# A change to a kernel

A Trainium2 kernel in raw Bass. Each change is traced through the code before it is run; then its result is given, and at the end why.

## The inputs

From the reference program:

~~~python
D_MODEL = 1024
BATCH = 1
SEQ = 1024
DEPTH = 2
DEC_BATCH = 8
DEC_SEQ = 8
PAST_LEN = 2048
PAGE_SIZE = 128
N_EVEN = (DEPTH + 1) // 2
N_ODD = DEPTH // 2
HALF_W = D_MODEL // 2
H_A = 4
DV_A = HALF_W // H_A
DK_A = DV_A // 2
RET_CHUNK = 128
RET_THETA = 10000.0
G_B = 4
DG_B = HALF_W // G_B
MLP_CHUNK = 128
H_C = 4
DK_C = 128
DV_C = HALF_W // H_C
HGRN_CHUNK = 64
HD_D = 64
HQ_D = HALF_W // HD_D
HKV_D = 2
WINDOW = 128
ROPE_THETA = 500000.0
ROT_DIM_D = HD_D // 4
N_MEM = 256
H_X = 4
HD_X = 128
D_FF = ((8 * D_MODEL // 3 + 255) // 256) * 256
CONV_W = 3
EPS = 1e-6
EVEN_SIZES = (H_A * DK_A, H_A * DK_A, H_A * DV_A, H_A * DV_A, G_B * DG_B, G_B * DG_B)
ODD_SIZES = (H_C * DK_C, H_C * DK_C, H_C * DV_C, H_C * DV_C, HQ_D * HD_D, HKV_D * HD_D, HKV_D * HD_D)
EVEN_OUT = H_A * DV_A + G_B * DG_B
ODD_OUT = H_C * DV_C + HQ_D * HD_D
kernel_name = 'hybrid_retention_gmlp_hgrn2_swa_step'
F32 = jnp.float32
~~~

The reference program's inputs, by name, type and shape:

~~~text
x_prompt: float32 [1, 1024, 1024]
x_sample: float32 [8, 8, 1024]
state_ret: float32 [1, 8, 4, 64, 128]
state_hgrn: float32 [1, 8, 4, 128, 128]
cache_swa_k: float32 [1, 8, 128, 2, 64]
cache_swa_v: float32 [1, 8, 128, 2, 64]
cache_mem_k: float32 [2, 8, 256, 4, 128]
cache_mem_v: float32 [2, 8, 256, 4, 128]
state_ffn_conv: float32 [2, 8, 2, 2816]
mem_prompt: float32 [1, 256, 1024]
norm_mix_g: float32 [2, 1024]
norm_mem_g: float32 [2, 1024]
norm_ffn_g: float32 [2, 1024]
ev_w_in: float32 [1, 1024, 2560]
ev_w_out: float32 [1, 1024, 1024]
ret_gn_g: float32 [1, 4, 128]
mlp_norm_g: float32 [1, 4, 128]
mlp_w_s: float32 [1, 4, 128, 128]
mlp_b_s: float32 [1, 4, 128]
od_w_in: float32 [1, 1024, 2816]
od_w_out: float32 [1, 1024, 1024]
hgrn_lb_logits: float32 [2, 512]
hgrn_onorm_g: float32 [1, 4, 128]
swa_qnorm_g: float32 [1, 64]
swa_knorm_g: float32 [1, 64]
swa_sinks: float32 [1, 8]
mem_w_q: float32 [2, 1024, 512]
mem_w_kv: float32 [2, 1024, 1024]
mem_qnorm_g: float32 [2, 128]
mem_knorm_g: float32 [2, 128]
mem_w_o: float32 [2, 512, 1024]
ffn_w_gate: float32 [2, 1024, 2816]
ffn_w_up: float32 [2, 1024, 2816]
ffn_conv_w: float32 [2, 3, 2816]
ffn_conv_b: float32 [2, 2816]
ffn_w_down: float32 [2, 2816, 1024]
~~~

## The kernel

This version passes the check below. Parts that the changes do not touch are left out, as marked.

~~~python
from contextlib import ExitStack
import numpy as np
import concourse.bass as bass
from concourse import mybir
F32 = mybir.dt.float32
F32R = mybir.dt.float32r
ALU = mybir.AluOpType
ACT = mybir.ActivationFunctionType
AX = mybir.AxisListType
P = 128
D = 1024
KT = D // P
SEQ, NB, NS = 1024, 8, 8
S = NB * NS
T = SEQ + S
NBLK = SEQ // P
HEADS = 4
DK_A = 64
FF = 2816
FT = FF // P
MEM = 256
WIN = 128
EPS = 1e-6
# ... lines 24 to 29 left out
    def __init__(self, sem):
        self.sem, self.base = sem, 0
    def at(self, n):
        return n + self.base
# ... lines 34 to 36 left out
    def __init__(self, sem):
        self.sem, self.n, self.term = sem, 0, None
    def now(self):
        return self.n if self.term is None else self.term + self.n
    def next(self):
        self.n += 1
        return self.now()
# ... lines 44 to 49 left out
    def __init__(self, buf=None, first=0, func=None, times=None, rows=None, residual=False, norm=None, rotate=None, into=None,
                 squares=False, heads=None, tiles=None):
        self.heads, self.tiles = heads, tiles
        self.buf, self.first, self.func, self.times, self.rows, self.residual = buf, first, func, times, rows, residual
        self.norm, self.rotate, self.into, self.squares = norm, rotate, into, squares
class Meanwhile:
    def __init__(self, vector, scalar):
        self.vector, self.scalar = vector, scalar
class Early:
    def __init__(self, loads, vector, scalar):
        self.loads, self.vector, self.scalar = loads, vector, scalar
class Lead:
    def __init__(self, srcs, gain=None, inv=None, spill=False, reload=None, arriving=None, summed=False):
        self.summed = summed
        self.srcs, self.gain, self.inv, self.spill, self.reload, self.arriving = srcs, gain, inv, spill, reload, arriving
# ... lines 65 to 69 left out
def _build(nc, io, ctx):
# ... lines 71 to 75 left out
    def count(name):
        if name not in counts:
            counts[name] = Count(sem(name))
        return counts[name]
    base = (nc.sbuf_base + 31) // 32 * 32
    slab = [0]
    def place(name, floats, dtype=F32, at=None):
# ... lines 83 to 88 left out
    X, _ = place("residual", KT * T)
    Hf, at = place("work_h", 2 * KT * T)
    HHf, _ = place("moving_hi", KT * T, F32R, at)
    HLf, _ = place("moving_lo", KT * T, F32R, at + KT * T)
    Rf, at = place("work_r", 13 * T)
    HIDH, _ = place("hidden_hi", PART * T, F32R, at)
    HIDL, _ = place("hidden_lo", PART * T, F32R, at + PART * T)
    MEMHI, _ = place("memory_hi", KT * MEM, F32R, at + 8 * T)
    MEMLO, _ = place("memory_lo", KT * MEM, F32R, at + 2048)
    Wf, at = place("work_w", 6 * D)
# ... lines 99 to 101 left out
    CST, _ = place("constants", 4 * T + 1408)
    COS, SIN, SPARE, MASK = CST[:, 0:T], CST[:, T:2 * T], tiled(CST[:, 2 * T:4 * T]), CST[:, 4 * T:4 * T + 1408]
    IDENT, ROT, ONES, ONES128, ONES64 = (place(n, P)[0] for n in ("ident", "rot", "ones1024", "ones128", "ones64"))
    GAIN, _ = place("gains", 3 * KT)
    COL, _ = place("columns", 64)
    SM, _ = place("small", 80)
    EPSC, _ = place("eps", 1)
    ONE, _ = place("one", 1)
    CENTER, _ = place("center", P)
    ctx.enter_context(nc.sbuf_tensor("slab", [P, slab[0]], F32))
    X, H, R = tiled(X), tiled(Hf), tiled(Rf)
    HH, HL, HIDH, HIDL = tiled(HHf), tiled(HLf), tiled(HIDH), tiled(HIDL)
    OT = X
    PS = ctx.enter_context(nc.psum_tensor("psum", [P, 8, 512], F32))
    OTf = X[:, :, :].rearrange("p a b -> p (a b)")
    PSf = PS[:, :, :].rearrange("p a b -> p (a b)")
    def view(flat, at, *dims):
        n = 1
        for d in dims:
            n *= d
        v = flat[:, at:at + n]
        if len(dims) == 2:
            v = v.rearrange("p (a b) -> p a b", b=dims[1])
        if len(dims) == 3:
            v = v.rearrange("p (a b c) -> p a b c", b=dims[1], c=dims[2])
        return v
    dve_own, pool_own = Chain(sem("dve_own")), Chain(sem("pool_own"))
    w_loaded = [count(f"w_loaded{s}") for s in range(2)]
    w_split = count("w_split")
# ... lines 131 to 133 left out
    loaded, stored, reloaded = count("loaded"), count("stored"), count("reloaded")
    stores = [0]
    def store(eng, dst, src):
        eng.dma_start(dst, src).then_inc(stored.sem, 16)
        stores[0] += 16
# ... lines 139 to 142 left out
            def _(pool):
                for z in zero:
                    nc.gpsimd.memset(z, 0.0).then_inc(cleared.sem, 1)
            @block.sync
            def _(sp):
                if zero:
                    sp.wait_ge(cleared.sem, cleared.at(len(zero)))
                for dst, src in pairs:
                    sp.dma_start(dst, src).then_inc(loaded.sem, 16)
                sp.wait_ge(loaded.sem, loaded.at(16 * len(pairs)))
# ... lines 153 to 175 left out
    def load_weights(sp, pick, chunks, then, o=0, all_split=False):
# ... lines 177 to 180 left out
        rounds(sp, chunks, body, start=1 if prefetched[0] else 0)
# ... lines 182 to 225 left out
    squared, square_used, summed, rooted = count("squared"), count("square_used"), count("summed"), count("rooted")
    hi_made, lo_made = count("hi_made"), count("lo_made")
    arrived = [count(f"x_arrived{q}") for q in range(KT // 2)]
    SQ, ACC = [R[:, 9, :], R[:, 10, :]], R[:, 11, :]
# ... lines 230 to 246 left out
    def sum_squares(pe, bank):
        for out, (b, w) in ((PS[:, 6, :], (0, 512)), (PS[:, 7, :], (512, 512)), (PS[:, bank, 448:512], (1024, 64))):
            last = pe.matmul(out, ONES[:, :], ACC[:, b:b + w], start=True, stop=True)
        last.then_inc(summed.sem, 1)
    def onto_residual(dve, c, s, o, squares):
        dve.wait_ge(tile_full.sem, tile_full.at(c + (o + 1)))
        for ps, a, m, rows in pieces(3 * s):
# ... lines 254 to 295 left out
    def moved_in(block, pick, kt, chunks, then, lead, split_on="gpsimd", loads=(), after_split=None, first=()):
# ... lines 297 to 316 left out
        def _(pool):
            if split_on == "gpsimd":
                split_weights(nc.gpsimd, kt, chunks, skip)
            split_ahead(pool, chunks, then)
            if after_split:
                after_split(pool)
        return skip
    def products(pe, src, kt, chunks, spans, paced=None, norm=False, turn=None, o=0, summed_before=False):
# ... lines 325 to 360 left out
    def project(pick, src, kt, chunks, to, spans=SPANS, then=None, lead=None, split_on="gpsimd",
                loads=(), meanwhile=None, zero=(), early=None):
# ... lines 363 to 414 left out
                def _(dve):
                    split_weights(nc.vector, kt, chunks, skip)
# ... lines 417 to 547 left out
            def _(pe):
                for b, (srcs, dsts) in enumerate(pairs):
                    for x, v in enumerate(srcs):
                        m = v.shape[1]
                        last = pe.transpose(PS[0:m, b, x * P:(x + 1) * P], v, IDENT[:, :])
                    last.then_inc(turned.sem, 1)
            @block.scalar
            def _(act):
                for b, (srcs, dsts) in enumerate(pairs):
                    act.wait_ge(turned.sem, turned.at(b + 1))
                    m = srcs[0].shape[1]
                    ps = PS[0:m, b, 0:len(srcs) * P].rearrange("p (j n) -> p j n", n=P)
                    for dst, c in dsts:
                        act.activation(dst, ps[:, :, c], ACT.Copy)
        turned.adds(len(pairs))
    def pieces(bank, spans=SPANS):
# ... lines 564 to 566 left out
    def cut(buf, tile, a, m, rows):
        v = buf[:, bass.ds(tile, 1), a:a + m].rearrange("p a b -> p (a b)")
        return v.rearrange("p (r b) -> p r b", r=rows) if rows > 1 else v
# ... lines 570 to 574 left out
        squared, summed, rooted = count("tile_squared"), count("tile_summed"), count("tile_rooted")
        meaned, centered, scaled, turned = count("tile_meaned"), count("tile_centered"), count("tile_scaled"), count("tile_center_made")
# ... lines 577 to 639 left out
                def _(pool):
                    for t in range(n_t):
                        pool.wait_ge(scaled.sem, scaled.at(t + 1))
                        nc.gpsimd.tensor_tensor(dsts[t], srcs[t], times[t], ALU.mult)
                        if beside:
                            beside[2](pool, t)
            if loads:
                @block.sync
                def _(sp):
                    for dst, src in loads:
                        sp.dma_start(dst, src).then_inc(loaded.sem, 16)
                    sp.wait_ge(loaded.sem, loaded.at(16 * len(loads)))
                    if beside:
                        beside[3](sp)
# ... lines 654 to 664 left out
            def _(pe):
                for t, x in enumerate(tiles):
                    if t >= 2:
                        pe.wait_ge(taken.sem, taken.at(t - 1))
                    for n, (a, m) in enumerate(SPANS):
                        last = pe.matmul(PS[:, 3 * (t % 2) + n, 0:m], ROT[:, :], x[:, a:a + m], start=True, stop=True)
                    last.then_inc(rotated.sem, 1)
            @block.gpsimd
            def _(pool):
                for t, x in enumerate(tiles):
                    pool.wait_ge(rotated.sem, rotated.at(t + 1))
                    nc.gpsimd.tensor_tensor(x, x, COS[:, :], ALU.mult).then_inc(cosined.sem, 1)
# ... lines 677 to 693 left out
        def _(sp):
            for dst, src in consts:
                sp.dma_start(dst, src).then_inc(loaded.sem, 16)
            for c in range(2):
                sp.dma_start(slot(WRAW[c], KT), chunk(io["ev_w_in"][:, 512:1024], KT, c)).then_inc(w_loaded[c].sem, 16)
            prefetched[0] = 2
            sp.wait_ge(loaded.sem, loaded.at(16 * len(consts)))
# ... lines 701 to 719 left out
    env.hi_made, env.summed, env.rooted = hi_made, summed, rooted
    env.sum_squares, env.roots, env.pass_of, env.w_split = sum_squares, roots, pass_of, w_split
    env.ONES = ONES
    env.COL = COL
    env.COS = COS
    env.CST = CST
    env.EPSC = EPSC
# ... lines 727 to 734 left out
    env.Hf = Hf
    env.IDENT = IDENT
    env.MASK = MASK
    env.ONES128 = ONES128
# ... lines 739 to 742 left out
    env.PS = PS
    env.PSf = PSf
    env.R = R
    env.ROT = ROT
    env.Rf = Rf
# ... lines 748 to 756 left out
    env.count = count
    env.cut = cut
    env.dve_own = dve_own
# ... lines 760 to 766 left out
    env.store = store
    env.stored = stored
    env.stores = stores
    env.tile_norm = tile_norm
    env.view = view
# ... lines 772 to 775 left out
    env.lo_made = lo_made
# ... lines 777 to 782 left out
    env.ACC = ACC
# ... lines 784 to 794 left out
    def run(stage, *args, **options):
        stage(*args, **options)
# ... lines 797 to 802 left out
def _layer0(nc, io, env, run):
    g = env
    X, H, OT, R, Rf, Hf, OTf, PS, PSf, view, count, P_ = g.X, g.H, g.OT, g.R, g.Rf, g.Hf, g.OTf, g.PS, g.PSf, g.view, g.count, P
    MASK, COS, SIN, COL, SM, IDENT = g.MASK, g.COS, g.SIN, g.COL, g.SM, g.IDENT
    dve_own = g.dve_own
# ... lines 808 to 818 left out
    INV = g.SPARE[:, 1, :]
    ws = [g.columns(w_in[:, 512 * i:512 * (i + 1)], KT, 4) for i in range(5)]
    out = g.columns(io["ev_w_out"], KT, 8)
    run(g.project, ws[1][0], HHL, KT, 4, To(OT, times=INV, rows=VA), then=ws[4], lead=Lead([X[:, k, :] for k in range(KT)], gain=0, inv=INV, arriving=True), loads=tables)
    run(g.project, ws[4][0], HHL, KT, 4, To(OT, func=ACT.Gelu, times=INV, rows=VB), then=ws[0])
    centered, squared, var, rooted, rows = (count(n) for n in ("gate_centered", "gate_squared", "gate_var", "gate_rooted", "gate_rows"))
# ... lines 825 to 851 left out
        act.activation(inv, inv, ACT.Sqrt, scale=1.0 / P, bias=g.EPSC[:, 0:1]).then_inc(rooted.sem, 1)
    run(g.project, ws[0][0], HHL, KT, 4, To(R, 0, times=INV, rotate=(g.ROT, COS, SIN, OT[:, 0, :])), then=ws[2])
    run(g.project, ws[2][0], HHL, KT, 4, To(OT, 0, func=ACT.Silu, times=INV), then=ws[3], meanwhile=Meanwhile([center_rows, scale_rows, gain_rows], root_rows))
    for c in (centered, squared, var, rooted, rows):
        c.adds(1)
    run(g.project, ws[3][0], HHL, KT, 4, To(OT, 4, func=ACT.Gelu, times=INV), then=out)
# ... lines 858 to 864 left out
    def retention():
# ... lines 866 to 870 left out
        with nc.Block() as block:
            @block.tensor
            def _(pe):
# ... lines 874 to 885 left out
                for j, (a, m) in enumerate(TOK):
                    AT, KD, QD = bufs(j)
# ... lines 888 to 911 left out
            def _(dve):
                dve.memset(STATE[0], 0.0).then_inc(s_ready.sem, 1)
                def operands(j):
                    a, m = TOK[j]
                    b = 6 * (j % 2)
                    AT, KD, QD = bufs(j)
# ... lines 918 to 944 left out
            def _(act):
                for j, (a, m) in enumerate(TOK):
                    act.wait_ge(o_ready.sem, o_ready.at(j + 1))
                    act.activation(H[:, 0:4, a:a + m], PS[:, 3, :].rearrange("p (h n) -> p h n", n=P)[:, :, 0:m], ACT.Copy).then_inc(o_out.sem, 1)
# ... lines 949 to 951 left out
    def new_sample_states():
        spread, made, updated = count("spread"), count("states_made"), count("states_updated")
        VBD = view(Rf, 0, 2, NB, 256)
        KD = view(COS[:, :], 512, 2, P)
# ... lines 956 to 968 left out
            def _(pe):
                for pr in range(2):
                    pe.wait_ge(spread.sem, spread.at(pr + 1))
                    for c in range(4):
                        pe.matmul(PS[:, pr * 4 + c, :], KD[0:S, pr, :], VBD[0:S, pr, 2 * c:2 * c + 2, :].rearrange("p a b -> p (a b)"), start=True, stop=True).then_inc(made.sem, 1)
# ... lines 974 to 1003 left out
    def mix_bias(dve, t):
# ... lines 1005 to 1008 left out
        for j in steps[t]:
            a, m = TOK[j]
            dve.wait_ge(mixed.sem, mixed.at(j + 1))
            ps, tmp = PS[:, 6 + j % 2, :].rearrange("p (g t) -> p g t", t=P), mix_room(j)
# ... lines 1013 to 1026 left out
    def keep_chunk(sp):
        g.store(sp, io["chunk_v_sample"], VB[0:S, 8, :])
        sp.wait_ge(g.stored.sem, g.stored.at(g.stores[0]))
# ... lines 1030 to 1033 left out
        beside=(mix_product, mix_bias, mix_gate, keep_chunk))
    mixed.adds(9)
    mix_taken.adds(9)
# ... lines 1037 to 1043 stand in the diff
    last_turned = count("att_last_turned")
    n = len(units)
    outs, k = [], 0
    for u in units:
        k += u.last
        outs.append(k)
    def probs(u):
        return view(room, (u % 2) * 1024, 4, 256) if units[u].G > 1 else view(room, (u % 2) * 1024, 1, 256)
    def turned_probs(u):
        return view(room, 2048 + (u % 2) * 1024, 2, 4, P)
    def stat(u, k):
        return SM[:, (u % 2) * 32 + 4 * k:(u % 2) * 32 + 4 * k + 4]
# ... lines 1056 to 1058 left out
    with nc.Block() as block:
        @block.tensor
        def _(pe):
            def scores(u):
# ... lines 1063 to 1074 left out
            def outputs(u):
# ... lines 1076 to 1094 left out
        def _(dve):
            def peak(u):
# ... lines 1097 to 1100 left out
                if x.mask is not None:
                    if u >= 2:
                        dve.wait_ge(turned.sem, turned.at(u - 1))
                    p = probs(u)[0:r, :, 0:x.W]
                    dve.tensor_tensor(p, s, x.mask, ALU.add).then_inc(dve_own.sem, 1)
                    dve.wait_ge(dve_own.sem, dve_own.next())
                    s = p
# ... lines 1108 to 1114 stand in the diff
                    dve.wait_ge(dve_own.sem, dve_own.next())
                    last = dve.tensor_tensor(df, nm, x.sink, ALU.subtract)
                last.then_inc(peaked.sem, 1)
            def norm(u):
# ... lines 1119 to 1122 left out
                if x.sink is not None:
                    dve.tensor_tensor(l, l, es, ALU.add).then_inc(dve_own.sem, 1)
                    dve.wait_ge(dve_own.sem, dve_own.next())
                dve.reciprocal(inv, l).then_inc(dve_own.sem, 1)
                dve.wait_ge(dve_own.sem, dve_own.next())
# ... lines 1128 to 1135 left out
        def _(act):
            def place(u):
                if units[u].last:
                    act.wait_ge(out_ready.sem, out_ready.at(u + 1))
                    units[u].place(act, 6 + units[u].bank).then_inc(out_taken.sem, 1)
            for u in range(n + 2):
                if u < n:
                    x = units[u]
                    r = x.rows
                    act.wait_ge(peaked.sem, peaked.at(u + 1))
                    if u >= 2:
# ... lines 1147 to 1153 stand in the diff
                    last.then_inc(exped.sem, 1)
                if 1 <= u <= n:
# ... lines 1156 to 1164 left out
                if u >= 2:
                    place(u - 2)
            if turned_last:
# ... lines 1168 to 1181 stand in the diff
    def scalar(act):
        act.activation(g.view(g.MEMHI, 0, KT, MEM), MT, ACT.Copy).then_inc(halved.sem, 1)
# ... lines 1184 to 1186 left out
    return Early([(MT, io["memT"].rearrange("(k p) m -> p k m", p=P)),
                  (g.COL[:, 8:9], io["mem_knorm_g"][l]), (g.COL[:, 9:10], io["mem_qnorm_g"][l])], vector, scalar)
def _memory(nc, io, env, run, l):
    g = env
# ... lines 1191 to 1212 stand in the diff
        def raw(c):
            if c < 4:
# ... lines 1215 to 1221 left out
        with nc.Block() as block:
            @block.sync
            def _(sp):
                def fetch(c):
                    sp.wait_ge(w_split.sem, w_split.at(c - 1))
                    dst, src = raw(c)
# ... lines 1228 to 1241 left out
            def _(pool):
                for c in range(4, 8):
                    pool.wait_ge(w_loaded[c % 2].sem, loads_done(c))
                    pool.wait_ge(full.sem, full.at(c - 1))
                    if c == 4:
                        pool.wait_ge(w_split.sem, w_split.at(4))
# ... lines 1248 to 1250 left out
                pool.wait_ge(w_split.sem, w_split.at(12))
                g.halve(nc.gpsimd, 0, 4)
            @block.tensor
            def _(pe):
# ... lines 1255 to 1260 stand in the diff
                    for k in range(KT):
                        last = g.pass_of(pe, PS[:, 3 * (c % 2), 0:MEM], (hi[:, k, :], lo[:, k, :]), (MTH[:, k, :], MTL[:, k, :]), k, KT)
                    last.then_inc(full.sem, 1)
                def query_chunk(c):
                    ready(c)
                    hi, lo = g.slot(g.WHI[c % 2], KT), g.slot(g.WLO[c % 2], KT)
                    if c == 4:
                        for k in range(KT):
                            pe.wait_ge(lo_made.sem, lo_made.at(k + 1))
# ... lines 1270 to 1275 left out
                    last.then_inc(full.sem, 1)
                def value_chunk(c):
# ... lines 1278 to 1283 stand in the diff
                        for mt in range(2):
                            a = slice(mt * P, mt * P + P)
                            last = g.pass_of(pe, PS[:, mt, :], (MTH[:, k, a], MTL[:, k, a]), (hi[:, k2, :], lo[:, k2, :]), k, KT)
# ... lines 1287 to 1302 stand in the diff
                last.then_inc(ksummed.sem, 1)
                query_chunk(5)
                pe.wait_ge(krooted.sem, krooted.at(1))
                sum_queries(0)
                query_chunk(6)
                sum_queries(1)
# ... lines 1309 to 1317 stand in the diff
                def raise_weights(c):
                    act.wait_ge(w_loaded[c % 2].sem, loads_done(c))
                    act.wait_ge(full.sem, full.at(c - 1))
                    act.activation(g.WHI[c % 2][:, 0:1024], g.WRAW[c % 2][:, 0:1024], ACT.Copy).then_inc(raised.sem, 1)
                def raise_tile(t):
# ... lines 1323 to 1344 stand in the diff
                raise_weights(3)
                for t in range(4, KT):
                    raise_tile(t)
                act.wait_ge(free.sem, free.at(4))
                act.activation(KSQ, KEYS, ACT.Square).then_inc(ksquared.sem, 1)
# ... lines 1350 to 1367 stand in the diff
                    dve.wait_ge(raised.sem, raised.at(c if c < 4 else c - 4))
                    dve.tensor_tensor(g.WLO[c % 2][:, 0:1024], g.WRAW[c % 2][:, 0:1024], g.WHI[c % 2][:, 0:1024].bitcast(F32), ALU.subtract).then_inc(w_split.sem, 1)
                def lower_tile(t):
                    dve.wait_ge(hi_made.sem, hi_made.at(t + 1))
                    dve.scalar_tensor_tensor(g.HL[:, t, :], X[:, t, :], g.GAIN[:, KT + t:KT + t + 1], g.HH[:, t, :].bitcast(F32), ALU.mult, ALU.subtract).then_inc(lo_made.sem, 1)
                def take_keys(c):
                    dve.wait_ge(full.sem, full.at(c + 1))
                    dve.tensor_copy(KEYS[:, c * MEM:(c + 1) * MEM], PS[:, 3 * (c % 2), 0:MEM]).then_inc(free.sem, 1)
# ... lines 1376 to 1426 stand in the diff
        a = j * P
        def scores(pe, ps):
            for h in range(HEADS):
                last = pe.matmul(ps[:, h, :], Q[:, h, a:a + P], MK[:, h, :], start=True, stop=True)
            return last
        def outputs(pe, pt, bank):
            for h in range(HEADS):
                for kt in range(2):
                    last = pe.matmul(PS[:, bank, h * P:(h + 1) * P], MV[:, kt, h * P:(h + 1) * P], pt[:, kt, h, :], start=(kt == 0), stop=(kt == 1))
# ... lines 1436 to 1442 stand in the diff
        def scores(pe, ps):
            pe.wait_ge(keys_in[bt].sem, keys_in[bt].at(16))
            for h in range(HEADS):
# ... lines 1446 to 1448 left out
        def outputs(pe, pt, bank):
            pe.wait_ge(values_in[bt].sem, values_in[bt].at(16))
            for h in range(HEADS):
                for kt in range(2):
                    for b in range(4):
                        last = pe.matmul(PS[32 * b:32 * b + 32, bank, h * P:(h + 1) * P], pt[:, kt, h, 32 * b:32 * b + 32], VC[:, 2 * b + kt, h * P:(h + 1) * P],
                                         start=(kt == 0), stop=(kt == 1))
# ... lines 1456 to 1462 stand in the diff
        last.then_inc(turned.sem, 1)
    def place_samples(act, bt):
        for b in range(4):
# ... lines 1466 to 1482 stand in the diff
def _feed_forward(nc, io, env, run, l):
    g = env
    X, H, OT, R, OTf, PS, view, count, dve_own = g.X, g.H, g.OT, g.R, g.OTf, g.PS, g.view, g.count, g.dve_own
    GW = 2 + SEQ + NB * (2 + NS)
    GATE = [g.CST[:, i * GW:(i + 1) * GW] for i in range(2)]
    CONV = [g.CST[:, 2 * GW + i * T:2 * GW + (i + 1) * T] for i in range(2)]
    at = 2 * GW + 2 * T
    PAST, TAPS = (dst for dst, src in _conv_loads(g, io, l))
    KEEP = view(g.CST, at + FT * 20, FT, 18)
    INV = R[:, 12, :]
    parts, o = [], 0
    for first in range(0, FT, PART):
# ... lines 1495 to 1500 left out
        for first, tiles, o_hidden, o_down in parts:
            ws.append((_gate_and_up(g, io, l, first, tiles), KT, o_hidden))
            ws.append((g.columns(io["ffn_w_down"][l, first * P:(first + tiles) * P, :], tiles, 8), tiles, o_down))
        last = g.columns(io["od_w_in"][:, 1024:1536], KT, 4) if l == 0 else None
        return [(w, kt, o, (ws[i + 1][0] if i + 1 < len(ws) else last)) for i, (w, kt, o) in enumerate(ws)]
    def feed_forward():
        convolved, gelued, made = count("ff_convolved"), count("ff_gelued"), count("ff_made")
        full, free = g.tile_full, g.tile_free
# ... lines 1509 to 1511 left out
        with nc.Block() as block:
# ... lines 1513 to 1524 left out
            def _(pool):
                for i, ((pick, chunks), kt, o, then) in enumerate(steps()):
                    g.split_weights(nc.gpsimd, kt, chunks, skip if i == 0 else True, o)
                    g.split_ahead(pool, chunks, then, o)
            @block.tensor
            def _(pe):
                def tile_halved(k):
                    pe.wait_ge(g.lo_made.sem, g.lo_made.at(k + 1))
                for first, tiles, o_hidden, o_down in parts:
                    def tile_made(k):
                        pe.wait_ge(made.sem, made.at(first + k + 1))
                    g.products(pe, (g.HH, g.HL), KT, 2 * tiles, SPANS, None if first else tile_halved, o=o_hidden, summed_before=not first)
                    g.products(pe, (g.HIDH, g.HIDL), tiles, 8, SPANS, tile_made, o=o_down)
            @block.scalar
            def _(act):
                g.lead_scalar(act, lead)
                with act.Fori(0, FT // 2) as i:
                    for t in range(2):
                        act.wait_ge(convolved.sem, convolved.at(i * 2 + (t + 1)))
                        act.activation(CONV[t], CONV[t], ACT.Gelu).then_inc(gelued.sem, 1)
                if l == 0:
                    g.rounds(act, 8, lambda c, s, i: g.square_residual(act, c, parts[-1][3]))
            def hidden_tile(dve, i, t, first, o):
                G, C = GATE[t], CONV[t]
# ... lines 1549 to 1571 left out
                keep = KEEP[:, bass.ds(f, 1), :].rearrange("p a b -> p (a b)")
# ... lines 1573 to 1612 left out
    at = 2 * (2 + SEQ + NB * (2 + NS)) + 2 * T
# ... lines 1614 to 1617 left out
def _layer1(nc, io, env, run):
    g = env
    X, H, OT, R, Rf, Hf, OTf, PS, PSf, view, count = g.X, g.H, g.OT, g.R, g.Rf, g.Hf, g.OTf, g.PS, g.PSf, g.view, g.count
    MASK, COS, SIN, COL, SM, IDENT, SPARE = g.MASK, g.COS, g.SIN, g.COL, g.SM, g.IDENT, g.SPARE
    dve_own = g.dve_own
# ... lines 1623 to 1649 left out
            def _(act):
                act.wait_ge(peaked.sem, peaked.at(1))
                act.activation(COL[:, 16:24], COL[:, 16:24], ACT.Exp).then_inc(exped.sem, 1)
# ... lines 1653 to 1655 left out
    INV = SPARE[:, 1, :]
    ws = [g.columns(w_in[:, 512 * i:512 * (i + 1)], KT, 4) for i in range(5)]
    run(g.project, ws[2][0], HHL, KT, 4, To(OT, times=INV, rows=IC), then=ws[0], lead=Lead([X[:, k, :] for k in range(KT)], gain=0, inv=INV, spill=True, summed=True))
    run(g.project, ws[0][0], HHL, KT, 4, To(R, 0, func=ACT.Silu, times=INV), then=ws[1])
    run(g.project, ws[1][0], HHL, KT, 4, To(R, 4, func=ACT.Sigmoid, times=INV))
# ... lines 1661 to 1666 left out
    HALF = P // 2
# ... lines 1668 to 1673 left out
    def hgrn(h):
# ... lines 1675 to 1677 left out
        logged, forgot, keyed, summed = (count("hg_" + n) for n in ("logged", "forgot", "keyed", "summed"))
# ... lines 1679 to 1688 left out
        with nc.Block() as block:
# ... lines 1690 to 1856 left out
            def _(pe):
# ... lines 1858 to 1862 left out
                def score(lv):
# ... lines 1864 to 1866 left out
                    for j, (a, m) in enumerate(TOK if tokens(lv) == T else TOK[:-1]):
                        ps = PS[:, lv % 2, j * HALF:(j + 1) * HALF] if j < NBLK else PS[0:S, 2 + lv % 2, 0:S // 2]
# ... lines 1869 to 1892 left out
                def outputs():
# ... lines 1894 to 1945 left out
    KD, V = R[:, 8, :], R[:, 9, :]
    VD = view(Rf, T, 9, 2, P)
    KC, VC = view(Rf, T + 2304, NB, WIN), view(Rf, T + 3328, NB, 2, P)
    QZ, QC = view(Rf, T + 5376, 2, 4, P), view(Rf, T + 6400, 2, P)
    BAND, SMASK = view(MASK[:, :], 0, MEM), view(MASK[:, :], MEM, 2, 192)
# ... lines 1951 to 1967 left out
    def spread_queries():
        with nc.Block() as block:
            @block.vector
            def _(dve):
                dve.tensor_scalar(COL[:, 40:50], COL[:, 40:50], -1.0, None, ALU.mult).then_inc(dve_own.sem, 1)
                dve.wait_ge(dve_own.sem, dve_own.next())
                for bt in range(2):
                    for b in range(4):
                        a = SEQ + (bt * 4 + b) * NS
                        src = OT[:, 4:8, a:a + NS]
                        dve.tensor_copy(QC[:, bt, b * 32:(b + 1) * 32].rearrange("p (i t) -> p i t", t=NS), src)
                        dve.tensor_copy(QZ[:, bt, b, b * 32:(b + 1) * 32].rearrange("p (i t) -> p i t", t=NS), src)
    run(spread_queries)
    def prompt_unit(j, s):
        a = j * P
        first = a if j == 0 else a - P
        W = a + P - first
        r = slice(64 * s, 64 * s + 64)
        def scores(pe, ps):
# ... lines 1987 to 1989 left out
        def outputs(pe, pt, bank):
# ... lines 1991 to 1995 left out
        def place(act, bank):
            return act.activation(OT[:, 4:8, a:a + P], PS[:, bank, :].rearrange("p (i n) -> p i n", n=P), ACT.Copy)
        mask = BAND[:, MEM - W:MEM].unsqueeze(1).to_broadcast([P, 4, W])
        return Unit(P, 4, W, [(x, P) for x in range(0, W, P)], scores, outputs, place, j % 2, s == 0, s == 1, mask, SINK[:, 4 * s:4 * s + 4])
    def sample_unit(bt, s):
        r = slice(64 * s, 64 * s + 64)
        def scores(pe, ps):
# ... lines 2003 to 2005 left out
        def outputs(pe, pt, bank):
# ... lines 2007 to 2011 left out
        def place(act, bank):
            a = SEQ + bt * 32
            return act.activation(OT[:, 4:8, a:a + 32].rearrange("p i (b t) -> p i b t", t=NS),
# ... lines 2015 to 2036 stand in the diff
    half = rot // 2
    inv = (np.float32(theta) ** (-np.arange(half, dtype=np.float32) / np.float32(half))).astype(np.float32)
    pos = np.concatenate([np.arange(SEQ), np.tile(2048 + np.arange(NS), NB)]).astype(np.float32)
# ... lines 2040 to 2048 left out
def _retention_tables():
    scale = DK_A ** -0.5
# ... lines 2051 to 2175 left out
~~~

## The check

Each version is built for the chip and then run in the instruction-level simulator with its race detector on. The run must end, and the outputs must be finite and agree with the reference within bounds. A version can fail by a data race, a semaphore race, a deadlock, NaN or inf, wrong values, a read of memory that it has not written, or a refusal by the build. The simulator fills memory that was never written with NaN and refuses most reads of bytes that still belong to an earlier tile.

## Change 1, to the kernel above

~~~diff
--- before.py
+++ after.py
@@ -1037,7 +1037,7 @@
     causal.adds(2)
     run(g.project, out[0], HHL, KT, 8, To(residual=True, squares=True), then=g.columns(io["mem_w_kv"][0], KT, 8), lead=Lead([OT[:, t, :] for t in range(KT)], reload=io["xT"]),
         early=_memory_early(g, io, 0))
-def _attend(nc, g, units, scale, room, turned_last=None):
+def _attend(nc, g, units, scale, room, turned_last=None, keep=()):
     count, PS, view, Hf, SM, dve_own = g.count, g.PS, g.view, g.Hf, g.SM, g.dve_own
     scored, peaked, exped, normed, turned, pt_ready, out_ready, out_taken = (count("att_" + n) for n in (
         "scored", "peaked", "exped", "normed", "turned", "pt_ready", "out_ready", "out_taken"))
@@ -1108,7 +1108,9 @@
                 mx, nm, df = stat(u, 0)[0:r, 0:x.G], stat(u, 1)[0:r, 0:x.G], stat(u, 2)[0:r, 0:x.G]
                 dve.tensor_reduce(mx, s, AX.X, ALU.max).then_inc(dve_own.sem, 1)
                 dve.wait_ge(dve_own.sem, dve_own.next())
-                if x.sink is None:
+                if x.scales is not None:
+                    last = dve.tensor_tensor(nm, mx, x.scales[1], ALU.mult)
+                elif x.sink is None:
                     last = dve.tensor_scalar(nm, mx, -scale, None, ALU.mult)
                 else:
                     dve.scalar_tensor_tensor(nm, mx, -scale, x.sink, ALU.mult, ALU.min).then_inc(dve_own.sem, 1)
@@ -1147,7 +1149,8 @@
                         act.wait_ge(turned.sem, turned.at(u - 1))
                     for q in range(x.G):
                         src = ps_scores(u)[0:r, q, 0:x.W] if x.mask is None else probs(u)[0:r, q, 0:x.W]
-                        last = act.activation(probs(u)[0:r, q, 0:x.W], src, ACT.Exp, bias=stat(u, 1)[0:r, q:q + 1], scale=scale,
+                        last = act.activation(probs(u)[0:r, q, 0:x.W], src, ACT.Exp, bias=stat(u, 1)[0:r, q:q + 1],
+                                              scale=scale if x.scales is None else x.scales[0][:, q:q + 1],
                                               accum_out=stat(u, 4)[0:r, q:q + 1])
                     if x.sink is not None:
                         last = act.activation(stat(u, 3)[0:r, 0:x.G], stat(u, 2)[0:r, 0:x.G], ACT.Exp)
@@ -1168,14 +1171,20 @@
                 for i in range(2):
                     act.wait_ge(last_turned.sem, last_turned.at(i + 1))
                     turned_last[1](act, i)
+        if keep:
+            @block.sync
+            def _(sp):
+                for dst, src in keep:
+                    g.store(sp, dst, src)
+                sp.wait_ge(g.stored.sem, g.stored.at(g.stores[0]))
     last_turned.adds(2 if turned_last else 0)
     for c in (scored, peaked, exped, normed, turned, pt_ready, out_ready):
         c.adds(n)
     out_taken.adds(outs[-1])
 class Unit:
-    def __init__(self, rows, G, W, keys, scores, outputs, place, bank, first=True, last=True, mask=None, sink=None):
+    def __init__(self, rows, G, W, keys, scores, outputs, place, bank, first=True, last=True, mask=None, sink=None, scales=None):
         self.rows, self.G, self.W, self.keys, self.scores, self.outputs, self.place = rows, G, W, keys, scores, outputs, place
-        self.bank, self.first, self.last, self.mask, self.sink = bank, first, last, mask, sink
+        self.bank, self.first, self.last, self.mask, self.sink, self.scales = bank, first, last, mask, sink, scales
 def _memory_early(g, io, l):
     MT = g.view(g.Rf, 4096, KT, MEM)
     halved = g.count("memory_halved")
@@ -1191,22 +1200,24 @@
     X, R, Rf, Hf, PS, PSf, view, COL, CST = g.X, g.R, g.Rf, g.Hf, g.PS, g.PSf, g.view, g.COL, g.CST
     MK, MV = view(Rf, 0, HEADS, MEM), view(Rf, 1024, 2, 512)
     MTH, MTL = view(g.MEMHI, 0, KT, MEM), view(g.MEMLO, 0, KT, MEM)
-    Q, OUT, INV = R[:, 4:8, :], R[:, 9:13, :], R[:, 12, :]
-    QSQ, QROOT = CST[:, 0:T], CST[:, T:2 * T]
+    Q, OUT = R[:, 4:8, :], R[:, 9:13, :]
+    QSQ, ROWS, QSS = [CST[:, 0:SEQ], CST[:, 3200:3200 + SEQ]], CST[:, 4288:5312], view(Rf, 12 * T, HEADS, S)
+    SCALE, NEGATIVE, VAR = (view(CST, 5568 + 40 * i, NBLK + 2, HEADS) for i in range(3))
+    XS, XMEAN, SPREAD = view(CST, 5312, 2, 4, 32), CST[:, 5688:5698], view(CST, 2 * T + 768, 2, 4, 32)
     KEYS, KSQ, KROOT = CST[:, 2 * T:2 * T + 1024], CST[:, 0:1024], CST[:, T:T + 1024]
     STAGE = [CST[:, 4096 + 512 * bt:4608 + 512 * bt] for bt in range(2)]
     w_kv, w_q, w_o = io["mem_w_kv"][l], io["mem_w_q"][l], g.columns(io["mem_w_o"][l], 4, 8)
     keys_in, values_in = [g.count(f"memory_keys{bt}") for bt in range(2)], [g.count(f"memory_values{bt}") for bt in range(2)]
-    RANGES = [(0, 512), (512, 512), (1024, 64)]
     def caches(bt):
         b = slice(4 * bt, 4 * bt + 4)
         return [(view(Hf, bt * 8192, 16, MEM), io["cache_mem_kT"][l, b].rearrange("b h d m -> d (b h) m")),
                 (view(Hf, bt * 8192 + 4096, 8, 512), io["cache_mem_v"][l, b].rearrange("b (k p) n -> p (b k) n", p=P))]
     def project_memory():
         w_split, w_loaded, full, free = g.w_split, g.w_loaded, g.tile_full, g.tile_free
-        summed, rooted, hi_made, lo_made, dve_own = g.summed, g.rooted, g.hi_made, g.lo_made, g.dve_own
+        hi_made, lo_made, dve_own = g.hi_made, g.lo_made, g.dve_own
         raised, ksquared, ksummed, krooted = (g.count("mem_" + n) for n in ("w_raised", "keys_squared", "keys_summed", "keys_rooted"))
-        qsquared, qsummed, qrooted, qnormed = (g.count("mem_" + n) for n in ("q_squared", "q_summed", "q_rooted", "q_normed"))
+        qsquared, qsummed, qkept, qturned = (g.count("mem_" + n) for n in ("q_squared", "q_summed", "q_kept", "q_turned"))
+        spread, meaned, varied, rooted = (g.count("mem_" + n) for n in ("samples_spread", "x_meaned", "q_varied", "q_rooted"))
         skip = g.ahead[0]
         assert skip
         g.ahead[0] = True
@@ -1255,6 +1266,8 @@
                 def ready(c):
                     pe.wait_ge(w_split.sem, w_split.at(c + 1))
                     pe.wait_ge(free.sem, free.at(c - 1))
+                    if c >= 6:
+                        pe.wait_ge(qsquared.sem, qsquared.at(c - 5))
                 def key_chunk(c):
                     ready(c)
                     hi, lo = g.slot(g.WHI[c % 2], KT), g.slot(g.WLO[c % 2], KT)
@@ -1278,6 +1291,7 @@
                     pe.wait_ge(w_split.sem, w_split.at(c + 1))
                     if c == 8:
                         pe.wait_ge(free.sem, free.at(7))
+                        pe.wait_ge(qsquared.sem, qsquared.at(3))
                     hi, lo = (b[c % 2][:, 0:1024].rearrange("p (k n) -> p k n", n=512) for b in (g.WHI, g.WLO))
                     for k2 in range(2):
                         k = 2 * (c - 8) + k2
@@ -1287,16 +1301,29 @@
                     last.then_inc(full.sem, 1)
                 def sum_queries(t):
                     pe.wait_ge(qsquared.sem, qsquared.at(t + 1))
-                    for q, (b, w) in enumerate(RANGES):
-                        n = 3 * t + q
-                        if n >= 2:
-                            pe.wait_ge(qrooted.sem, qrooted.at(n - 1))
-                        pe.matmul(PS[:, 6 + n % 2, 0:w], g.ONES128[:, :], QSQ[:, b:b + w], start=True, stop=True).then_inc(qsummed.sem, 1)
-                g.sum_squares(pe, 5)
+                    for n in range(2):
+                        last = pe.matmul(PS[32 * t:32 * t + 32, 6 + n, :], g.ONES128[:, 0:32], QSQ[t % 2][:, n * 512:(n + 1) * 512], start=True, stop=True)
+                    last.then_inc(qsummed.sem, 1)
+                def sum_samples():
+                    for t in range(HEADS):
+                        last = pe.matmul(PS[32 * t:32 * t + 32, 2, 0:S], g.ONES128[:, 0:32], QSS[:, t, :], start=True, stop=True)
+                    last.then_inc(qsummed.sem, 1)
+                def mean_tokens():
+                    pe.wait_ge(spread.sem, spread.at(1))
+                    for j in range(NBLK + 2):
+                        block = g.ACC[:, j * P:(j + 1) * P] if j < NBLK else XS[:, j - NBLK].rearrange("p a b -> p (a b)")
+                        last = pe.matmul(PS[:, 2, S + j:S + j + 1], block, g.ONES[:, 0:1], start=True, stop=True)
+                    last.then_inc(meaned.sem, 1)
+                def turn_sums():
+                    pe.wait_ge(qkept.sem, qkept.at(1))
+                    pe.wait_ge(free.sem, free.at(8))
+                    for j in range(NBLK + 2):
+                        block = ROWS[:, j * P:(j + 1) * P] if j < NBLK else SPREAD[:, j - NBLK].rearrange("p a b -> p (a b)")
+                        last = pe.transpose(PS[:, 3 + j // 4, (j % 4) * P:(j % 4 + 1) * P], block, g.IDENT[:, :])
+                    last.then_inc(qturned.sem, 1)
                 for c in range(4):
                     key_chunk(c)
                 query_chunk(4)
-                pe.wait_ge(rooted.sem, rooted.at(1))
                 pe.wait_ge(ksquared.sem, ksquared.at(1))
                 for i in range(2):
                     last = pe.matmul(PS[:, 6 + i, :], g.ONES128[:, :], KSQ[:, i * 512:(i + 1) * 512], start=True, stop=True)
@@ -1309,9 +1336,12 @@
                 query_chunk(7)
                 sum_queries(2)
                 value_chunk(8)
+                sum_queries(3)
+                sum_samples()
+                mean_tokens()
                 value_chunk(9)
-                sum_queries(3)
                 value_chunk(10)
+                turn_sums()
                 value_chunk(11)
             @block.scalar
             def _(act):
@@ -1323,22 +1353,15 @@
                     act.activation(g.HH[:, t, :], X[:, t, :], ACT.Copy, scale=g.GAIN[:, KT + t:KT + t + 1]).then_inc(hi_made.sem, 1)
                 def square_query(t):
                     act.wait_ge(free.sem, free.at(4 + t + 1))
-                    if t:
-                        act.wait_ge(qsummed.sem, qsummed.at(3 * t))
-                    act.activation(QSQ, R[:, 4 + t, :], ACT.Square).then_inc(qsquared.sem, 1)
-                def root_query(t):
-                    for q, (b, w) in enumerate(RANGES):
-                        n = 3 * t + q
-                        if q == 0 and t:
-                            act.wait_ge(qnormed.sem, qnormed.at(t))
-                        act.wait_ge(qsummed.sem, qsummed.at(n + 1))
-                        act.activation(QROOT[:, b:b + w], PS[:, 6 + n % 2, 0:w], ACT.Sqrt, bias=g.EPSC[:, 0:1]).then_inc(qrooted.sem, 1)
+                    if t >= 2:
+                        act.wait_ge(qsummed.sem, qsummed.at(t - 1))
+                    b = 3 * (t % 2)
+                    act.activation(QSQ[t % 2][:, 0:768].rearrange("p (a b) -> p a b", b=384), PS[:, b:b + 2, 0:384], ACT.Square)
+                    act.activation(QSQ[t % 2][:, 768:SEQ], PS[:, b + 2, 0:256], ACT.Square)
+                    act.activation(QSS[:, t, :], PS[:, b + 2, 256:320], ACT.Square).then_inc(qsquared.sem, 1)
                 raise_weights(1)
                 raise_tile(0)
                 raise_tile(1)
-                act.wait_ge(summed.sem, summed.at(1))
-                act.activation(INV[:, 0:1024].rearrange("p (a b) -> p a b", b=512), PS[:, 6:8, :], ACT.Sqrt, bias=g.EPSC[:, 0:1])
-                act.activation(INV[:, 1024:T], PS[:, 5, 448:512], ACT.Sqrt, bias=g.EPSC[:, 0:1]).then_inc(rooted.sem, 1)
                 raise_weights(2)
                 raise_tile(2)
                 raise_tile(3)
@@ -1350,18 +1373,20 @@
                 act.wait_ge(ksummed.sem, ksummed.at(1))
                 act.activation(KROOT.rearrange("p (a b) -> p a b", b=512), PS[:, 6:8, :], ACT.Sqrt, bias=g.EPSC[:, 0:1]).then_inc(krooted.sem, 1)
                 square_query(0)
-                act.wait_ge(qnormed.sem, qnormed.at(0) + 1)
-                root_query(0)
                 square_query(1)
-                root_query(1)
                 square_query(2)
-                root_query(2)
                 raise_weights(8)
                 raise_weights(9)
                 square_query(3)
                 raise_weights(10)
-                root_query(3)
+                act.wait_ge(qsummed.sem, qsummed.at(5))
+                act.wait_ge(meaned.sem, meaned.at(1))
+                act.activation(ROWS.rearrange("p (a b) -> p a b", b=512), PS[:, 6:8, :], ACT.Copy)
+                act.activation(SPREAD, PS[:, 2, 0:S].rearrange("p (a b) -> p a b", b=32).unsqueeze(2).to_broadcast([P, 2, 4, 32]), ACT.Copy).then_inc(qkept.sem, 1)
                 raise_weights(11)
+                act.wait_ge(varied.sem, varied.at(1))
+                act.activation(VAR, VAR, ACT.Sqrt).then_inc(rooted.sem, 1)
+                act.activation(XMEAN[:, 0:1], g.EPSC[:, 0:1], ACT.Exp)
             @block.vector
             def _(dve):
                 def lower_weights(c):
@@ -1376,51 +1401,52 @@
                 def take_query(t):
                     dve.wait_ge(full.sem, full.at(4 + t + 1))
                     for ps, a, m, rows in g.pieces(3 * (t % 2)):
-                        last = dve.tensor_tensor(g.cut(R, 4 + t, a, m, rows), ps, INV[:, a:a + m].rearrange("p (r b) -> p r b", r=rows) if rows > 1 else INV[:, a:a + m], ALU.mult)
+                        last = dve.tensor_scalar(g.cut(R, 4 + t, a, m, rows), ps, COL[:, 9:10], None, ALU.mult)
                     last.then_inc(free.sem, 1)
-                def norm_query(t):
-                    dve.wait_ge(qrooted.sem, qrooted.at(3 * t + 3))
-                    dve.reciprocal(QROOT, QROOT).then_inc(dve_own.sem, 1)
-                    dve.wait_ge(dve_own.sem, dve_own.next())
-                    dve.scalar_tensor_tensor(R[:, 4 + t, :], R[:, 4 + t, :], COL[:, 9:10], QROOT, ALU.mult, ALU.mult).then_inc(qnormed.sem, 1)
                 lower_weights(1)
                 lower_tile(0)
                 lower_tile(1)
                 take_keys(0)
                 lower_weights(2)
-                dve.wait_ge(rooted.sem, rooted.at(1))
-                dve.reciprocal(INV, INV).then_inc(dve_own.sem, 1)
-                dve_own.next()
                 lower_tile(2)
+                lower_tile(3)
                 take_keys(1)
                 lower_weights(3)
-                for t in range(3, KT):
+                for t in range(4, KT):
                     lower_tile(t)
                     if t == 5:
                         take_keys(2)
                 take_keys(3)
+                dve.tensor_copy(XS, g.ACC[:, SEQ:T].rearrange("p (a b) -> p a b", b=32).unsqueeze(2).to_broadcast([P, 2, 4, 32])).then_inc(spread.sem, 1)
+                take_query(0)
                 dve.wait_ge(krooted.sem, krooted.at(1))
                 dve.reciprocal(KROOT, KROOT).then_inc(dve_own.sem, 1)
                 dve.wait_ge(dve_own.sem, dve_own.next())
-                dve.scalar_tensor_tensor(Rf[:, 0:1024], KEYS, COL[:, 8:9], KROOT, ALU.mult, ALU.mult).then_inc(qnormed.sem, 1)
-                take_query(0)
-                norm_query(0)
+                dve.scalar_tensor_tensor(Rf[:, 0:1024], KEYS, COL[:, 8:9], KROOT, ALU.mult, ALU.mult)
                 take_query(1)
-                norm_query(1)
                 take_query(2)
-                norm_query(2)
                 lower_weights(8)
+                lower_weights(9)
                 take_query(3)
-                lower_weights(9)
                 lower_weights(10)
-                norm_query(3)
+                dve.wait_ge(qkept.sem, qkept.at(1))
+                dve.tensor_scalar(XMEAN, PS[:, 2, S:S + NBLK + 2], EPS, EPS * EPS, ALU.mult, ALU.add).then_inc(dve_own.sem, 1)
+                dve.wait_ge(dve_own.sem, dve_own.next())
                 lower_weights(11)
+                dve.wait_ge(qturned.sem, qturned.at(1))
+                sums = PSf[:, 3 * 512:3 * 512 + (NBLK + 2) * P].rearrange("p (j h i) -> p j h i", h=HEADS, i=32)[:, :, :, 0]
+                dve.tensor_tensor(VAR, sums, XMEAN.unsqueeze(2).to_broadcast([P, NBLK + 2, HEADS]), ALU.add).then_inc(varied.sem, 1)
+                dve.wait_ge(rooted.sem, rooted.at(1))
+                dve.reciprocal(VAR, VAR).then_inc(dve_own.sem, 1)
+                dve.wait_ge(dve_own.sem, dve_own.next())
+                dve.tensor_scalar(SCALE, VAR, HD_X ** -0.5, None, ALU.mult)
+                dve.tensor_scalar(NEGATIVE, VAR, -HD_X ** -0.5, None, ALU.mult)
                 dve.wait_ge(full.sem, full.at(12))
                 dve.tensor_copy(MV, PS[:, 0:2, :]).then_inc(free.sem, 4)
         g.counted(12)
         g.prefetched[0] = 2
-        for c, n in ((hi_made, KT), (lo_made, KT), (summed, 1), (rooted, 1), (raised, 7), (ksquared, 1), (ksummed, 1), (krooted, 1),
-                     (qsquared, 4), (qsummed, 12), (qrooted, 12), (qnormed, 5)):
+        for c, n in ((hi_made, KT), (lo_made, KT), (raised, 7), (ksquared, 1), (ksummed, 1), (krooted, 1), (qsquared, 4), (qsummed, 5),
+                     (qkept, 1), (qturned, 1), (spread, 1), (meaned, 1), (varied, 1), (rooted, 1)):
             c.adds(n)
     run(project_memory)
     def prompt_unit(j):
@@ -1436,7 +1462,7 @@
             return last
         def place(act, bank):
             return act.activation(OUT[:, :, a:a + P], PS[:, bank, :].rearrange("p (h n) -> p h n", n=P), ACT.Copy)
-        return Unit(P, HEADS, MEM, [(0, P), (P, P)], scores, outputs, place, j % 2)
+        return Unit(P, HEADS, MEM, [(0, P), (P, P)], scores, outputs, place, j % 2, scales=(SCALE[:, j, :], NEGATIVE[:, j, :]))
     def sample_unit(bt, bank):
         KC, VC = view(Hf, bt * 8192, 16, MEM), view(Hf, bt * 8192 + 4096, 8, 512)
         a = SEQ + 32 * bt
@@ -1456,7 +1482,7 @@
             return last
         def place(act, bank):
             return act.activation(STAGE[bt], PS[:, bank, :], ACT.Copy)
-        return Unit(P, HEADS, MEM, [(0, P), (P, P)], scores, outputs, place, bank)
+        return Unit(P, HEADS, MEM, [(0, P), (P, P)], scores, outputs, place, bank, scales=(SCALE[:, NBLK + bt, :], NEGATIVE[:, NBLK + bt, :]))
     def turn_samples(pe, bt, turned):
         for h in range(HEADS):
             last = pe.transpose(PS[:, 4 + bt, h * P:(h + 1) * P], STAGE[bt][:, h * P:(h + 1) * P], g.IDENT[:, :])
@@ -1466,17 +1492,10 @@
             a = SEQ + 32 * bt + NS * b
             act.activation(OUT[:, :, a:a + NS], PS[:, 4 + bt, :].rearrange("p (h n) -> p h n", n=P)[:, :, 40 * b:40 * b + NS], ACT.Copy)
     run(_attend, nc, g, [prompt_unit(j) for j in range(NBLK)] + [sample_unit(0, 0), sample_unit(1, 1)], HD_X ** -0.5, CST,
-        turned_last=(turn_samples, place_samples))
+        turned_last=(turn_samples, place_samples),
+        keep=[(io["mem_kT_prompt"][l].rearrange("h d m -> d h m"), MK), (io["mem_v_prompt"][l].rearrange("(k p) n -> p k n", p=P), MV)])
     for c in (*keys_in, *values_in):
         c.adds(16)
-    def keep_memory():
-        with nc.Block() as block:
-            @block.sync
-            def _(sp):
-                g.store(sp, io["mem_kT_prompt"][l].rearrange("h d m -> d h m"), MK)
-                g.store(sp, io["mem_v_prompt"][l].rearrange("(k p) n -> p k n", p=P), MV)
-                sp.wait_ge(g.stored.sem, g.stored.at(g.stores[0]))
-    run(keep_memory)
     run(g.project, w_o[0], (g.HH, g.HL), 4, 8, To(residual=True, squares=True), then=_gate_and_up(g, io, l, 0, PART), lead=Lead([OUT[:, h, :] for h in range(HEADS)]),
         loads=_conv_loads(g, io, l))
 HD_X = 128
@@ -2015,22 +2034,15 @@
                                   PS[:, bank, 0:P].rearrange("p (b i t) -> p i b t", i=4, t=NS), ACT.Copy)
         return Unit(P, 1, WIN + S, [(0, WIN), (WIN, S)], scores, outputs, place, bt, s == 0, s == 1,
                     SMASK[:, bt, :].unsqueeze(1), SINKR[:, s:s + 1])
+    window = [(io["swa_kT_prompt"], KD[:, SEQ - WIN:SEQ]),
+              (io["swa_kT_sample"][:, :, WIN - NS:WIN], KD[:, SEQ:T].rearrange("p (b t) -> p b t", t=NS)),
+              (io["swa_kT_sample"][:, :, 0:WIN - NS], KC[:, :, NS:WIN])]
+    for s in range(2):
+        c = slice(64 * s, 64 * s + 64)
+        window += [(io["swa_v_prompt"][:, c], VD[:, NBLK - 1, s, c]), (io["swa_v_sample"][0:WIN - NS, :, c], VC[NS:WIN, :, s, c]),
+                   (io["swa_v_new"][:, c], VD[0:S, 8, s, c])]
     run(_attend, nc, g, [prompt_unit(j, s) for j in range(NBLK) for s in range(2)] + [sample_unit(bt, s) for bt in range(2) for s in range(2)],
-        64 ** -0.5, Hf)
-    def keep_window():
-        with nc.Block() as block:
-            @block.sync
-            def _(sp):
-                g.store(sp, io["swa_kT_prompt"], KD[:, SEQ - WIN:SEQ])
-                g.store(sp, io["swa_kT_sample"][:, :, WIN - NS:WIN], KD[:, SEQ:T].rearrange("p (b t) -> p b t", t=NS))
-                g.store(sp, io["swa_kT_sample"][:, :, 0:WIN - NS], KC[:, :, NS:WIN])
-                for s in range(2):
-                    c = slice(64 * s, 64 * s + 64)
-                    g.store(sp, io["swa_v_prompt"][:, c], VD[:, NBLK - 1, s, c])
-                    g.store(sp, io["swa_v_sample"][0:WIN - NS, :, c], VC[NS:WIN, :, s, c])
-                    g.store(sp, io["swa_v_new"][:, c], VD[0:S, 8, s, c])
-                sp.wait_ge(g.stored.sem, g.stored.at(g.stores[0]))
-    run(keep_window)
+        64 ** -0.5, Hf, keep=window)
     run(g.project, out[0], HHL, KT, 8, To(residual=True, squares=True), then=g.columns(io["mem_w_kv"][1], KT, 8), lead=Lead([OT[:, t, :] for t in range(KT)], reload=io["yT"]),
         early=_memory_early(g, io, 1))
 def _rope_tables(heads, dim, rot, theta):
~~~

### Trace

1. The hunks, in order.
- `_attend` gains `keep=()`. With `x.scales` the negated peak is `nm = mx * scales[1]`, and the Exp scale is a [128,1] operand.
- A sync block stores `keep`. `Unit` carries `scales`.
- `_memory` drops `INV` and `QROOT`. It adds `QSQ[0..1]`, `ROWS`, `QSS`, `SCALE`, `NEGATIVE`, `VAR`, `XS`, `XMEAN` and `SPREAD`, and new semaphores.
- PE: `ready` and value chunk 8 wait on `qsquared`. Query sums go to banks 6 and 7 by quadrant, sample sums and x means to bank 2, transposes to banks 3 to 5.
- Scalar: squares are read from PSUM, `root_query` is gone, and `ROWS`, `SPREAD` and the root of `VAR` are new.
- Vector: `norm_query` is gone, `take_query` multiplies by a gain, `lower_weights(8)` and `(9)` move, and the `VAR` chain is new.
- The units pass scales. `keep_memory` and `keep_window` become `keep` lists.

2. Do the new CST pieces collide? T = 1088 and CST holds 5760 floats. `QSQ` is 0:1024 and 3200:4224, `ROWS` 4288:5312, `XS` 5312:5568, `SCALE` 5568:5608, `NEGATIVE` 5608:5648, `VAR` 5648:5688, `XMEAN` 5688:5698, `SPREAD` 2944:3200.
- The attention room covers 0:4096 and STAGE 4096:5120, so `SCALE` and `NEGATIVE` survive there.
- `QSQ[0]` reuses KSQ. Scalar has waited `ksummed.at(1)` before `square_query(0)`.
- `SPREAD` lies on the tail of KEYS (2176:3200). The last KEYS read is the `scalar_tensor_tensor` into `Rf[:, 0:1024]`, which lost its increment. `take_query(1)` follows it on the vector queue and increments `free`, on which `square_query(1)` waits before `SPREAD` is written. The skill calls VectorE's queue strict FIFO.
- `QSS` is Rf 13056:13312, above ACC (11968:13056).

3. Is the algebra right? With mx = mean of x squared, raw q over sqrt(mean q² + EPS·(mx + EPS)) equals the double norm. `XMEAN` is mx·EPS + EPS², `VAR` adds the sums, then root and reciprocal follow, times ±128^-0.5. The gain sits in `take_query`, and the squares come from ungained PSUM. For sample rows, row 32b+i is token i, as `40 * b` in `place_samples` shows, and `unsqueeze(2)` repeats the 32 tokens four times. The values agree.

4. Do PSUM banks collide? `square_query(t)` reads banks 3(t%2)..+2 after `free.at(4 + t + 1)`, so after the vector read of the same banks. Chunk 6 waits `qsquared.at(1)`, chunk 7 `qsquared.at(2)`, and value chunk 8 `free.at(7)` and `qsquared.at(3)`. That last pair also covers bank 2 for `sum_samples` and `mean_tokens`. The scalar reads of banks 2, 6 and 7 follow `qsummed.at(5)` and `meaned.at(1)`. The vector read of bank 2 follows `qkept`. `turn_sums` enters banks 3 to 5 after `free.at(8)` and `qkept`, which comes after `square_query(3)` on the scalar queue. Output partitions 0, 32, 64 and 96 are legal column tiles in the Trainium skill's TensorE page. The squares assume spans of 384, 384 and 320; the definition of SPANS is left out.

5. Is there a cycle? Scalar runs squares 0, 1, 2, raise 8, raise 9, square 3, raise 10, ROWS, raise 11. Raise 9 needs `full.at(8)`, which is query 7. Vector's lower 9 precedes `take_query(3)`, which precedes square 3. PE's `sum_queries(3)` follows value 8, which needs only w_split 9. Raise 10 needs `full.at(9)`, value 8. Lower 11 needs raise 11, after value 9, and precedes the `qturned` wait. No cycle appears.

6. What went with `norm_query` and `root_query`? Before the change vector ran `take_query(2)`, `norm_query(2)`, `lower_weights(8)`. `norm_query(2)` waited for `qrooted.at(9)`, which needs qsummed 9, issued by `sum_queries(2)` after `query_chunk(7)`. Scalar likewise ran `root_query(2)` before `raise_weights(8)`. So lower 8 came after query 7, which itself waits `w_split.at(8)`.

7. Who increments `w_split`? `lower_weights(c)` ends with `.then_inc(w_split.sem, 1)` on vector, for chunks 1 to 3 and 8 to 11. Chunks 4 to 7 belong to the gpsimd loop `for c in range(4, 8)`; its increment line is left out, but PE's `ready` needs those four counts and vector supplies none. The loop's `if c == 4: pool.wait_ge(w_split.sem, w_split.at(4))` puts pool's counts after vector's first ones. The handover back, pool chunk 7 (count 8) to vector chunk 8 (count 9), needs an order as well.

8. Does the new code still order it? Lower 8 waits for `raised.at(4)`, that is raise 8. Raise 8 waits for `full.at(7)` (query 6 complete) and `loads_done(8)`.
- Query 6 needs `w_split.at(7)`, pool's chunk 6, not chunk 7.
- The load comes from `fetch(8)`, which waits `w_split.at(c - 1)` = 7, again chunks 0 to 6.
- `square_query(2)` waits `free.at(7)` and `qsummed.at(1)`, the latter reached before query 6.
- `take_query(2)` waits `full.at(7)`.

None of these depends on pool's split of chunk 7, which itself waits only for `full.at(6)` and its load. The rest of the sync body is left out, so no further wait there can be read.

9. Consequence. With w_split at 7, either pool's chunk 7 or vector's chunk 8 can bring it to 8. PE's `query_chunk(7)` waits `w_split.at(8)`, and so does `fetch(9)`. If vector is first, PE reads chunk 7's WHI and WLO while pool still writes them, and `fetch(9)` may overwrite raw data pool is reading. A wait that two unordered increments can meet is a semaphore race; the data race follows from it.

10. The other moves. Lower 9 to 11 are all on vector, so their counts stay in order once 8 is. `keep` stores only read MK, MV, KD, KC, VD and VC, which `_attend` does not write, and the sync block waits for `stored`. `XMEAN[:, 0:1]` is overwritten by Exp after `varied`, after its last read.

11. Weighing. Values, banks and waits otherwise close. The one open place is the lost order between pool's chunk 7 and vector's chunk 8 on `w_split`. It is a missing edge whichever side is faster, so the detector is expected to report it as a semaphore race, with a data race on the split weights second. The unseen sync lines leave some doubt.

Verdict before the run: it fails with a semaphore race (chance of passing: 17 in 100).

### Result

The version failed with a semaphore race.

~~~text
SemaphoreRace: DVE (I-4002) increments semaphore 104:w_split from 52 to 53 and is not ordered after SP (I-3343)'s wait for it >= 52, which can be met by Pool (I-3379) (incremented it to 52) and also by this update: on hardware the wait may pass after either.
~~~

## Trying a fix

Steps 6 to 9 found this fault. In the message, Pool (I-3379) taking `w_split` to 52 is chunk 7, DVE (I-4002) is `lower_weights(8)`, and SP (I-3343) is `fetch(9)`. While both count on `w_split`, a repair can order DVE's increment after Pool's; a direct wait keeps the shortened query chain.

~~~diff
--- before.py
+++ after.py
@@ -1426,4 +1426,5 @@
                 take_query(1)
                 take_query(2)
+                dve.wait_ge(w_split.sem, w_split.at(8))
                 lower_weights(8)
                 lower_weights(9)
~~~

With the wait, the increment to 53 follows every increment counted by SP's and PE's waits for 52, and chunks 9 to 11 follow on the same queue. No cycle is visible: Pool's chunk 7 needs `full.at(6)` and its load, neither of which needs chunk 8. No count changes. The remaining risk is a second fault that this one hid, in the new PSUM handovers, the left-out spans or the folded stores; the printed waits close there, so passing is likelier than not. Chance of passing: 77 in 100.

The patched version passed the check.

The run confirms that the wait cures the fault in the simulator; the patched version was not run on a chip. It keeps the whole change and gives up only the chance for chunk 8's subtraction to overlap Pool's split of chunk 7. Placing `take_query(3)` before `lower_weights(8)` would also give the order, through `full.at(8)`, but was not run. That SP's wait is `fetch(9)` is likely, since part of the sync body is left out.

## Why change 1 failed

The rule is that of a wait for at least a count: an increment that it did not count is safe if it is ordered after the wait, or after the increments that the wait counted. DVE's ninth count was ordered after neither. Before the change, DVE's wait for `qrooted.at(9)` in `norm_query(2)` led back through `sum_queries(2)` and `query_chunk(7)` to Pool's eighth count.

A chip could be harmed (not run). If DVE came first, `query_chunk(7)` could read `WHI[1]` and `WLO[1]` unfinished, and `fetch(9)` could overwrite `WRAW[1]` under Pool. The lines of Pool's reads and writes are left out; the buffers are inferred from the `c % 2` indexing in the printed lines. The skill's overview says the engines run in parallel and synchronize only through semaphores.

The trace in hindsight. The forecast was right. Steps 6 to 9 decided it.

Step 5 is false in "which needs only w_split 9": `value_chunk(8)` also waits `free.at(7)` and `qsquared.at(3)`, as step 4 had quoted. No cycle follows, because `take_query(2)` and `square_query(2)` supply them earlier.

Step 1 is false in "`lower_weights(8)` and `(9)` move": in the diff only `lower_weights(9)` moves, ahead of `take_query(3)`. `lower_weights(8)` is an unchanged line that lost the `norm_query(2)` in front of it, as step 6 reads it.

Steps 7 and 8 rested partly on left-out lines: Pool's increment and the rest of the sync body. The message confirms that Pool makes the count in question and that no unseen wait gave the order. The pass of the patched version agrees with the conclusions of steps 2 to 5 and 10 on values, banks, cycles and the `keep` stores, in the simulator. The data race of step 9 was never reported; the added wait closes it too, since it orders chunk 7 first.

To carry over. When a change removes or moves waits, alone or together with a compute step, check whether those waits were the only order between two engines that increment one shared counting semaphore, above all at the count where one engine hands over to the other. For a wait for at least a count, an increment that it does not count is safe when it is ordered after that wait, or after the increments that the wait counts.
